# A change to a kernel

A Trainium2 kernel in raw Bass. Each change is traced through the code before it is run; then its result is given, and at the end why.

## The inputs

From the reference program:

~~~python
D_MODEL = 1024
BATCH = 1
SEQ = 1024
DEPTH = 2
N_MIXERS = 2
N_ATTN_LAYERS = (DEPTH + 1) // 2
N_MLSTM_LAYERS = DEPTH // 2
ATTN_HEADS = 16
ATTN_HEAD_DIM = D_MODEL // ATTN_HEADS
DILATION_PATTERNS = ((128, 1), (512, 4), (2048, 16))
N_GROUPS = len(DILATION_PATTERNS)
ATTN_GROUP_WIDTH = ATTN_HEADS * ATTN_HEAD_DIM
ATTN_IN_WIDTH = 3 * N_GROUPS * ATTN_GROUP_WIDTH
REL_BUCKETS = 32
REL_MAX_DISTANCE = 2048
MLSTM_HEADS = 4
MLSTM_V_DIM = D_MODEL // MLSTM_HEADS
MLSTM_QK_DIM = MLSTM_V_DIM // 2
MLSTM_CHUNK = 64
CONV_WIDTH = 4
MLSTM_QK_WIDTH = 2 * MLSTM_HEADS * MLSTM_QK_DIM
MLSTM_VW = MLSTM_HEADS * MLSTM_V_DIM
MLSTM_IN_WIDTH = MLSTM_QK_WIDTH + MLSTM_VW + D_MODEL + 2 * MLSTM_HEADS
D_FF = 4 * D_MODEL
EPS = 1e-6
kernel_name = "hybrid_dilated_attn_mlstm_trunk"
_drawn_inputs = setup_inputs
def setup_inputs(seed: int = 0) -> dict:
    key = jax.random.key(seed)
    ks = jax.random.split(key, 20)
    f32 = jnp.float32
    res_scale = (2.0 * DEPTH) ** -0.5
    nrm = lambda k, shape, sc: jax.random.normal(k, shape, f32) * sc
    f_bias = jnp.linspace(3.0, 6.0, MLSTM_HEADS, dtype=f32)
    gate_bias = jnp.concatenate([
        nrm(ks[9], (N_MLSTM_LAYERS, MLSTM_HEADS), 0.1),
        f_bias[None] + nrm(ks[10], (N_MLSTM_LAYERS, MLSTM_HEADS), 0.1)], axis=-1)
    return {
        "x": nrm(ks[0], (BATCH, SEQ, D_MODEL), 1.0),
        "mixer_norm": 1.0 + nrm(ks[1], (DEPTH, D_MODEL), 0.02),
        "mlp_norm": 1.0 + nrm(ks[2], (DEPTH, D_MODEL), 0.02),
        "rel_bias": nrm(ks[3], (REL_BUCKETS, N_GROUPS, ATTN_HEADS), 0.5),
        "attn_w_in": nrm(ks[4], (N_ATTN_LAYERS, D_MODEL, ATTN_IN_WIDTH), D_MODEL ** -0.5),
        "attn_q_gain": 1.0 + nrm(ks[5], (N_ATTN_LAYERS, N_GROUPS, ATTN_HEAD_DIM), 0.02),
        "attn_k_gain": 1.0 + nrm(ks[6], (N_ATTN_LAYERS, N_GROUPS, ATTN_HEAD_DIM), 0.02),
        "attn_w_out": nrm(ks[7], (N_ATTN_LAYERS, ATTN_GROUP_WIDTH, D_MODEL), ATTN_GROUP_WIDTH ** -0.5 * res_scale),
        "mlstm_w_in": nrm(ks[8], (N_MLSTM_LAYERS, D_MODEL, MLSTM_IN_WIDTH), D_MODEL ** -0.5),
        "mlstm_gate_bias": gate_bias,
        "mlstm_conv_w": nrm(ks[11], (N_MLSTM_LAYERS, CONV_WIDTH, MLSTM_QK_WIDTH), CONV_WIDTH ** -0.5),
        "mlstm_conv_b": nrm(ks[12], (N_MLSTM_LAYERS, MLSTM_QK_WIDTH), 0.02),
        "mlstm_out_gain": 1.0 + nrm(ks[13], (N_MLSTM_LAYERS, MLSTM_HEADS, MLSTM_V_DIM), 0.02),
        "mlstm_w_out": nrm(ks[14], (N_MLSTM_LAYERS, MLSTM_VW, D_MODEL), MLSTM_VW ** -0.5 * res_scale),
        "mlp_w_in": nrm(ks[15], (DEPTH, D_MODEL, D_FF), D_MODEL ** -0.5),
        "mlp_w_out": nrm(ks[16], (DEPTH, D_FF, D_MODEL), D_FF ** -0.5 * res_scale),
    }
def setup_inputs(seed=0):
    import zlib
    import numpy as np
    out = dict(_drawn_inputs(seed))
    spreads = {}
    factors = {'mixer_norm': 7.587,
     'mlp_norm': 3.364,
     'attn_q_gain': 8.0,
     'attn_k_gain': 8.0,
     'mlstm_conv_b': 200.0,
     'mlstm_out_gain': 186.36}
    for name, (base, spread) in spreads.items():
        noise = np.random.default_rng([zlib.crc32(name.encode()), seed]).standard_normal(out[name].shape)
        drawn = base * np.exp(spread * noise) if base else spread * noise
        out[name] = __import__('jax').numpy.asarray(drawn.astype(out[name].dtype))
    for name, factor in factors.items():
        out[name] = (out[name] * factor).astype(out[name].dtype)
    return out
~~~

## The kernel

This version passes the check below. Parts that the changes do not touch are left out, as marked.

~~~python
import math
from contextlib import ExitStack, contextmanager
import numpy as np
import concourse.bass as bass
from concourse import mybir
F32 = mybir.dt.float32
F32R = mybir.dt.float32r
ALU = mybir.AluOpType
ACT = mybir.ActivationFunctionType
AX = mybir.AxisListType
P = 128
DM = 1024
SEQ = 1024
KT = DM // P
TT = SEQ // P
HALF = 512
# ... lines 17 to 20 left out
HD = DM // HEADS
PAIRS = HEADS // 2
SECTIONS = PAIRS * NG
# ... lines 24 to 27 left out
MH = 4
DK = 128
DV = 256
CHUNKS = SEQ // P
DFF = 4 * DM
FCH = DFF // DM
# ... lines 34 to 48 left out
def split_matmul(pe, out, a_hi, a_lo, b_hi, b_lo, first, last):
    pe.matmul(out, a_hi, b_hi, start=first, stop=False)
    pe.matmul(out, a_hi, b_lo, start=False, stop=False)
    return pe.matmul(out, a_lo, b_hi, start=False, stop=last)
# ... lines 53 to 101 left out
        self.bias = [sb(f"bias{g}", [P, 2, 2 * P if g < 2 else P]) for g in range(NG)]
# ... lines 103 to 116 left out
        self.stream = WeightStream(nc, ctx, self.sem_of(nc), "first", [w_out[n] for n in range(KT)])
# ... lines 118 to 140 left out
def attention_phase(nc, ones, ident, buffers, first, banks, total, norm_gain, hT_hi, hT_lo, x_dram, x_rows, rel_bias, onehot, wqkv,
                    q_gain, k_gain, bias_dram, yT_dram):
    with ExitStack() as ctx:
# ... lines 144 to 146 left out
        w_hi, w_lo = (buffers.w0[0], buffers.w1[0]), (buffers.w0[1], buffers.w1[1])
# ... lines 148 to 159 left out
        bias = buffers.bias
# ... lines 161 to 184 left out
        part = sb("part", [64, NG, 2, 16])
        den = sb("den", [64, 2, 16])
        share = sb("share", [64, NG, 2, 16])
        ps_qk, ps_t, ps_s, ps_p, ps_o = banks[0:2], banks[3], banks[4:6], banks[6], banks[7]
        ps_bias = [ps_p, ps_o, ps_s[0]]
        stat_dram = nc.dram_tensor("stat_dram", [NG, 2, 2, SEQ], F32, kind="Internal").ap()
        v_dram = nc.dram_tensor("v_dram", [2, SEQ, P], F32, kind="Internal").ap()
# ... lines 192 to 197 left out
        scored, p_turned, pv_done = sem("scored"), sem("p_turned"), sem("pv_done")
# ... lines 199 to 383 left out
        def _(pe):
            def step(st, j):
# ... lines 386 to 455 left out
                def scores():
                    if has_unit(st, j, 0) and j % units_at_once((st - 1) % NG) == 0:
                        sec, head = unit(st, j, 0)
                        g, sp_ = sec % NG, sec % 2
                        if j == 0:
                            pe.wait_ge(turn_hi, T)
                            pe.wait_ge(turn_lo, T)
                        if has_unit(st, j, 1):
                            pe.wait_ge(exp_done, U)
                        for u in range(head, head + units_at_once(g)):
                            k0 = (u - 1) * P if has_prev(g, u) else u * P
                            for h in range(2):
                                rows = slice(HD * h, HD * h + HD)
                                mm = split_matmul(pe, unit_scores(h, g, u),
                                                  qk_hi[rows, sp_, 0, u * P:(u + 1) * P], qk_lo[rows, sp_, 0, u * P:(u + 1) * P],
                                                  qk_hi[rows, sp_, 1, k0:(u + 1) * P], qk_lo[rows, sp_, 1, k0:(u + 1) * P],
                                                  True, True)
                            mm.then_inc(scored, 1)
                def project(outputs, ks):
                    for k in ks:
                        pe.wait_ge(y_lo_done, k + 1)
                        for i in outputs:
# ... lines 478 to 494 left out
                            mm = split_matmul(pe, banks[i][:], wk_hi, wk_lo, y_hi[:, k, c0:c0 + HALF], y_lo[:, k, c0:c0 + HALF],
# ... lines 496 to 529 left out
        def _(act):
# ... lines 531 to 547 left out
            def step(st, j):
# ... lines 549 to 552 left out
                def exponentials():
                    if has_unit(st, j, 1):
# ... lines 555 to 560 left out
                        for h in range(2):
                            a = act.activation(prob[:, u % 2, h, c0:2 * P], unit_scores(h, g, u), ACT.Exp,
                                               bias=neg_max[:, sp_, h * TT + u:h * TT + u + 1],
                                               accum_out=stat[:, sp_, (2 + h) * TT + u:(2 + h) * TT + u + 1])
                        a.then_inc(exp_done, 1)
                def turned_tiles():
                    if 1 <= T <= TT * SECTIONS:
# ... lines 568 to 570 left out
                        for a in range(2):
                            ins = act.activation(perm_dest(qk_hi[:, sec % 2, a, :], g, t * P, P),
# ... lines 573 to 655 left out
        def _(dve):
# ... lines 657 to 680 left out
            def step(st, j):
# ... lines 682 to 706 left out
                def turned_tiles():
# ... lines 708 to 715 left out
                    if 1 <= T <= TT * SECTIONS:
# ... lines 717 to 719 left out
                        for a in range(2):
                            ins = dve.scalar_tensor_tensor(
# ... lines 722 to 782 left out
            def merge_step(st, j):
                if st >= 4 and (st - 4) % NG == 0:
# ... lines 785 to 795 left out
                    if j == 2:
# ... lines 797 to 803 left out
                        for g in range(NG):
                            ins = dve.tensor_tensor(nat(diff[:, g], g), m[g], nat(top[:], g), ALU.subtract)
                        ins.then_inc(diff_done, 1)
                    if j == 4:
# ... lines 808 to 817 left out
                        for g in range(NG):
                            ins = dve.tensor_tensor(share[:, g], grown[:, g], den[:], ALU.mult)
# ... lines 820 to 887 left out
class WeightStream:
    RAW = 2
    def __init__(self, nc, ctx, sem, name, pieces, done_at=None, begun=0):
        self.pieces, self.done_at, self.begun = pieces, done_at, begun
        self.raw = ctx.enter_context(nc.sbuf_tensor(f"{name}_raw", [P, self.RAW, DM], F32))
        self.hi = ctx.enter_context(nc.sbuf_tensor(f"{name}_w_hi", [P, 2, DM], F32R))
        self.lo = ctx.enter_context(nc.sbuf_tensor(f"{name}_w_lo", [P, 2, DM], F32R))
# ... lines 895 to 900 left out
    def high(self, act, n):
# ... lines 902 to 907 left out
        act.copy(self.hi[:, n % 2, :], self.raw[:, n % self.RAW, :]).then_inc(self.hi_done, 1)
    def low(self, pool, n):
        pool.wait_ge(self.hi_done, n + 1)
        pool.tensor_tensor(self.lo[:, n % 2, :], self.raw[:, n % self.RAW, :], self.hi[:, n % 2, :].bitcast(F32),
                           ALU.subtract).then_inc(self.lo_done, 1)
    def ready(self, pe, n):
        pe.wait_ge(self.lo_done, n + 1)
    def block(self, n, k):
        cols = slice(k * P, (k + 1) * P)
        return self.hi[:, n % 2, cols], self.lo[:, n % 2, cols]
    def row(self, n, kk):
        cols = slice(kk * HALF, (kk + 1) * HALF)
        return self.hi[:, n % 2, cols], self.lo[:, n % 2, cols]
CONV = 4
LINE_PAD = 24
PAD_COLS = SEQ + 56
QK_PIECES = 2 * MH
VO_CHUNKS = 4
VO_PIECES = 4 * VO_CHUNKS
# ... lines 927 to 933 stand in the diff
    def __init__(self, nc, ctx):
        sb = lambda n, s, d=F32: ctx.enter_context(nc.sbuf_tensor(f"plan_{n}", s, d))
        per_head = lambda n, d=F32: sb(n, [P, CHUNKS, MH], d)
        self.neg_A, self.inter, self.floor = per_head("neg_A"), per_head("inter"), per_head("floor")
        self.decay, self.key_w = per_head("decay"), per_head("key_w")
        self.a_hi, self.a_lo = per_head("a_hi", F32R), per_head("a_lo", F32R)
        self.mask = sb("mask", [P, MH, P], F32R)
        self.ones, self.ident = sb("ones", [P, P], F32R), sb("ident", [P, P], F32R)
class Mixer:
    def __init__(self, nc, ctx, qk, v1, gates, plan, og_dram, gate_w, gate_bias, conv_w, conv_b):
        sb = lambda n, s, d=F32: ctx.enter_context(nc.sbuf_tensor(f"mi_{n}", s, d))
        per_head = lambda n: sb(n, [P, CHUNKS, MH])
        CH = CHUNKS * MH
        self.qk, self.v1, self.gates, self.plan, self.og_dram = qk, v1, gates, plan, og_dram
# ... lines 948 to 950 left out
        self.size, self.low, self.log_f = per_head("size"), per_head("low"), per_head("log_f")
        self.b_sum, self.b_last, self.a = per_head("b_sum"), per_head("b_last"), per_head("a")
        self.run_max, self.a_max, self.A = per_head("run_max"), per_head("a_max"), per_head("A")
        self.m_before = sb("m_before", [P, CHUNKS + 1, MH])
# ... lines 955 to 960 left out
        self.cw = sb("cw", [P, QK_PIECES, CONV])
        self.cb = sb("cb", [P, QK_PIECES])
# ... lines 963 to 967 left out
class MlstmCell:
    def __init__(self, nc, ident, plan, qk, v1, og_dram):
        self.ident, self.plan, self.qk, self.v1, self.og_dram = ident, plan, qk, v1, og_dram
        with ExitStack() as below:
            sb = lambda n, s, d=F32: below.enter_context(nc.sbuf_tensor(f"mc_{n}", s, d))
            sb("hold", [P, CELL_HOLD])
            self.spread_hi, self.spread_lo = sb("spread_hi", [P, 2, MH, P], F32R), sb("spread_lo", [P, 2, MH, P], F32R)
            self.num = sb("num", [P, 3, MH, VW])
            self.carried = sb("carried", [P, 2, VW])
            self.junk = sb("junk", [P, DV])
            self.r_den, self.sums = sb("r_den", [P, 2, MH]), sb("sums", [P, 2, MH])
# ... lines 979 to 984 stand in the diff
            sb("right_hold", [P, SEQ])
            self.yT = sb("yT", [P, KT, SEQ])
            self.og = sb("og", [P, 2, DM])
            self.state = sb("state", [P, MH, VW])
    def begin(self, sem, banks, total, rstd):
        self.E = total[:].rearrange("p (c h s) -> p c h s", c=2, h=MH)
        self.kw = rstd[:].rearrange("p (c h s) -> p c h s", c=2, h=MH)
        self.ps_in, self.ps_s, self.ps_k, self.ps_w = [banks[0], banks[3]], banks[1], banks[2], banks[4]
        self.ps_st, self.ps_d = [banks[5], banks[6]], banks[7]
        self.ps_row = [self.ps_in[0], self.ps_in[1]] + [self.ps_s] * (CHUNKS - 2)
        self.ps_y = [self.ps_w, self.ps_k]
        self.og_in = [sem(f"mc_og_in{i}") for i in range(2)]
        self.built, self.spread_done, self.rows_mm = sem("mc_built"), sem("mc_spread_done"), sem("mc_rows_mm")
        self.E_done, self.scored, self.k_turned, self.W_done, self.W_turned = sem("mc_E_done"), sem("mc_scored"), sem("mc_k_turned"), sem("mc_W_done"), sem("mc_W_turned")
        self.WT_done, self.kw_done, self.within, self.from_state, self.grown = sem("mc_WT_done"), sem("mc_kw_done"), sem("mc_within"), sem("mc_from_state"), sem("mc_grown")
        self.carried_done, self.num_done, self.state_done = sem("mc_carried_done"), sem("mc_num_done"), sem("mc_state_done")
        self.den_step, self.meaned, self.factored = sem("mc_den_step"), sem("mc_meaned"), sem("mc_factored")
        self.table, self.summed, self.root = sem("mc_table"), sem("mc_summed"), sem("mc_root")
        self.y_done, self.y_turned, self.y_kept = sem("mc_y_done"), sem("mc_y_turned"), sem("mc_y_kept")
    def sync(self, sp):
        for c in range(CHUNKS):
            if c >= 2:
# ... lines 1007 to 1022 stand in the diff
        pool.memset(self.minus_half[:], -0.5).then_inc(self.built, 1)
        pool.memset(self.sums[:], 0.0).then_inc(self.built, 1)
        pool.wait_ge(self.built, 3)
        spread(2)
        for c in range(CHUNKS + 1):
            if c + 3 < CHUNKS:
                if c >= 2:
                    pool.wait_ge(self.y_done, MH * (c - 1))
                else:
                    pool.wait_ge(self.num_done, MH * c + 2)
                spread(c + 3)
            if c >= 1:
                pool.wait_ge(self.meaned, c)
# ... lines 1036 to 1052 stand in the diff
            if n >= 2:
                act.wait_ge(self.num_done, n - 1)
            act.activation(self.carried[:, n % 2, :], self.ps_st[n % 2][:, 0:VW], ACT.Copy,
                           scale=self.plan.inter[:, c, h:h + 1]).then_inc(self.carried_done, 1)
        def square_sum(c, h):
            if h == 0:
# ... lines 1059 to 1061 left out
            if h or c:
                act.wait_ge(self.summed, MH * c + h)
            act.activation(self.junk[:], self.num[:, c % 3, h, 0:DV], ACT.Square, scale=self.r_den[:, c % 2, h:h + 1],
                           accum_out=self.sums[:, c % 2, h:h + 1]).then_inc(self.summed, 1)
        def keep_y(c, part):
            act.wait_ge(self.y_turned, 2 * c + part + 1)
# ... lines 1068 to 1078 stand in the diff
                square_sum(c - 1, 0)
                square_sum(c - 1, 1)
            carry(c, 1)
# ... lines 1082 to 1100 stand in the diff
            keep_y(c, 0)
            keep_y(c, 1)
    def vector(self, dve):
        def weigh_scores(c):
            dve.wait_ge(self.scored, c + 1)
            dve.wait_ge(self.E_done, MH * (c + 1))
            if c >= 1:
                dve.wait_ge(self.W_turned, c)
            dve.tensor_tensor(self.W[:], self.ps_s[:].rearrange("p (h s) -> p h s", h=MH), self.E[:, c % 2], ALU.mult).then_inc(self.W_done, 1)
        def weigh_keys(c):
            dve.wait_ge(self.k_turned, c + 1)
            if c >= 2:
                dve.wait_ge(self.grown, MH * (c - 1))
            dve.tensor_tensor(self.kw[:, c % 2], self.ps_k[:].rearrange("p (h s) -> p h s", h=MH),
                              self.plan.key_w[:, c, :].rearrange("p (h o) -> p h o", o=1).to_broadcast([P, MH, P]), ALU.mult)\
                .then_inc(self.kw_done, 1)
        def head(c, h):
# ... lines 1118 to 1127 left out
            dve.scalar_tensor_tensor(self.state[:, h, :], self.state[:, h, :], self.plan.decay[:, c, h:h + 1], self.ps_d[:, 0:VW],
                                     ALU.mult, ALU.add).then_inc(self.state_done, 1)
        def denominators(c):
# ... lines 1131 to 1135 left out
            dve.scalar_tensor_tensor(r, den, -1.0, self.plan.floor[:, c, :], ALU.mult, ALU.max).then_inc(self.den_step, 1)
# ... lines 1137 to 1140 left out
        def mean_squares(c):
            dve.wait_ge(self.summed, MH * (c + 1))
            dve.tensor_scalar(self.sums[:, c % 2], self.sums[:, c % 2], 1.0 / DV, EPS, ALU.mult, ALU.add).then_inc(self.meaned, 1)
        def factors(c):
# ... lines 1145 to 1147 left out
            dve.tensor_tensor(self.factor[:], self.r_den[:, c % 2], self.rms[:], ALU.mult).then_inc(self.factored, 1)
        def outputs(c, heads):
            dve.wait_ge(self.factored, c + 1)
            dve.wait_ge(self.og_in[c % 2], 16 * (c // 2 + 1))
            for h in heads:
                if c >= 1:
# ... lines 1154 to 1165 stand in the diff
            head(c, 1)
            if c >= 2:
                outputs(c - 2, (2, 3))
            head(c, 2)
            head(c, 3)
            denominators(c)
            if c + 2 < CHUNKS:
                weigh_scores(c + 2)
            if c >= 1:
                mean_squares(c - 1)
            if c + 2 < CHUNKS:
                weigh_keys(c + 2)
        factors(CHUNKS - 2)
        outputs(CHUNKS - 2, range(MH))
# ... lines 1180 to 1221 stand in the diff
                pe.wait_ge(self.carried_done, n - 1)
            if c >= 1:
                pe.wait_ge(self.state_done, n - MH + 1)
            pe.matmul(self.ps_st[n % 2][:, 0:VW], self.qk[:, h, c * P:(c + 1) * P], self.state[:, h, :], start=True, stop=True)\
                .then_inc(self.from_state, 1)
            pe.wait_ge(self.WT_done, c + 1)
            if n >= 2:
                pe.wait_ge(self.num_done, n - 1)
            else:
                pe.wait_ge(self.E_done, MH * (n + 1))
            pe.matmul(self.ps_in[n % 2][:, 0:VW], self.WT[:, h, :], self.v1[:, c, h, :], start=True, stop=True).then_inc(self.within, 1)
            pe.wait_ge(self.kw_done, c + 1)
# ... lines 1234 to 1236 left out
        def turn_y(c, part):
            pe.wait_ge(self.y_done, MH * c + 2 * part + 2)
            if part == 0:
                pe.wait_ge(self.WT_done, min(c + 3, CHUNKS))
            else:
                pe.wait_ge(self.kw_done, min(c + 4, CHUNKS))
            if c:
                pe.wait_ge(self.y_kept, 2 * (c - 1) + part + 1)
            for j in range(4):
# ... lines 1246 to 1271 stand in the diff
                turn_y(c - 2, 0)
            if c < CHUNKS:
                head(c, 2)
# ... lines 1275 to 1282 stand in the diff
            sb("squared", [P, HALF]), sb("squares", [P, 2, HALF]))
def dense_block(nc, name, xT, total, rstd, ones, ident, hT_hi, hT_lo, hid, w_out, yT, first, banks, y_gain,
                w1, w2, mlp_gain, vo_qk_pieces, mix, cell, out_dram):
    with ExitStack() as ctx:
        sb = lambda n, s, d=F32: ctx.enter_context(nc.sbuf_tensor(f"{name}_{n}", s, d))
        begun = first is not None
        sem = ctx.enter_context(phase_semaphores(nc, f"{name}_", first.sems if begun else ()))
        mixes = mix is not None
        plan = mix.plan if mixes else None
        CH = CHUNKS * MH
        flat = lambda t: t[:].rearrange("p c h -> p (c h)")
        MLP0 = KT
        MIX0 = KT + 2 * KT * FCH
# ... lines 1296 to 1327 left out
        product, freed, tile_mm = sem("product"), sem("freed"), sem("tile_mm")
# ... lines 1329 to 1348 left out
        if begun:
            stream, gain, ps = first.stream, first.gain, banks
            stream.pieces, stream.done_at, stream.begun = pieces, piece_done, EARLY
        else:
            stream = WeightStream(nc, ctx, sem, name, pieces, piece_done)
            gain = sb("gain", [P, 2, KT])
            y_gain_sb = sb("y_gain", [P, KT])
            ps = [ctx.enter_context(nc.psum_tensor(f"{name}_ps{i}", [P, HALF], F32)) for i in range(8)]
# ... lines 1357 to 1365 left out
        conved, silu_done, q_scaled = sem("conved"), sem("silu_done"), sem("q_scaled")
        v_done, sig_done = sem("v_done"), sem("sig_done")
        const_set, gate_size, gate_lut, log_f_done = sem("const_set"), sem("gate_size"), sem("gate_lut"), sem("log_f_done")
        a_done, run_done, chain, plan_ready, plan_exps = sem("a_done"), sem("run_done"), sem("chain"), sem("plan_ready"), sem("plan_exps")
# ... lines 1370 to 1385 left out
        def _(sp):
            def store_gates(c):
                for t in range(TT):
# ... lines 1389 to 1391 left out
                    sp.dma_start(mix.og_dram[t, :, half_cols(c - VO_CHUNKS // 2)], mix.og_slot[slot]).then_inc(og_out[slot], 16)
# ... lines 1393 to 1397 left out
            for n in range(EARLY + 2 if begun else 2, len(pieces)):
                if mixes and n == MIX0 - 2:
# ... lines 1400 to 1403 left out
                    sp.dma_start(mix.gb[:], mix.gate_bias.to_broadcast([P, 2 * MH])).then_inc(small_in, 16)
# ... lines 1405 to 1408 left out
            if mixes:
                store_gates(VO_CHUNKS - 1)
                for i in range(OG_SLOTS):
                    sp.wait_ge(og_out[i], 16 * len(range(i, TT * VO_CHUNKS // 2, OG_SLOTS)))
# ... lines 1413 to 1420 left out
        def _(pool):
            for n in range(EARLY if begun else 0, MIX0):
                stream.low(pool, n)
            if mixes:
                stream.low(pool, MIX0)
                stream.low(pool, MIX0 + 1)
# ... lines 1427 to 1429 left out
                pool.memset(mix.upto[:], 1.0).then_inc(const_set, 1)
                pool.memset(mix.below[:], 0.0).then_inc(const_set, 1)
                pool.memset(mix.m_before[:, 0, :], 0.0).then_inc(const_set, 1)
                pool.wait_ge(const_set, 3)
                pool.affine_select(out=mix.upto[:], in_=mix.upto[:], compare_op=ALU.is_ge, fill=0.0, base=0,
                                   pattern=[[1, P]], channel_multiplier=-1).then_inc(const_set, 1)
                pool.affine_select(out=mix.below[:], in_=mix.below[:], compare_op=ALU.is_ge, fill=MASKED, base=0,
                                   pattern=[[-1, P]], channel_multiplier=1).then_inc(const_set, 1)
                pool.wait_ge(g_hi_done, 1)
# ... lines 1439 to 1446 stand in the diff
            def final_tile(stage, m):
                d, half = final_output(stage, m)
                cols = half_cols(half)
                count = 2 * KT * stage + m
                act.wait_ge(freed, read(final_key(stage, m)))
                act.activation(hT_hi[:, d, cols], xT[:, d, cols], ACT.Copy, scale=gain[:, stage, d:d + 1]).then_inc(h_hi_done, 1)
                if count >= 2:
                    act.wait_ge(x_summed, count - 1)
                act.activation(squares[:, m % 2], xT[:, d, cols], ACT.Square).then_inc(x_squared, 1)
# ... lines 1456 to 1462 left out
            if begun:
                stream.high(act, EARLY)
                stream.high(act, EARLY + 1)
                for m, i in enumerate(outs):
# ... lines 1467 to 1498 left out
            act.copy(mix.g_hi[:], mix.g_raw[:]).then_inc(g_hi_done, 1)
            for n in range(QK_PIECES):
# ... lines 1501 to 1504 left out
                act.activation(mix.qk[:, n, :], total[:], ACT.Silu, bias=mix.cb[:, n:n + 1]).then_inc(silu_done, 1)
                if n == 1:
                    act.wait_ge(const_set, 5)
                    act.copy(plan.mask[:], mix.below[:].rearrange("p (o s) -> p o s", o=1).to_broadcast([P, MH, P])).then_inc(const_set, 1)
                    act.copy(plan.ones[:], ones[:]).then_inc(const_set, 1)
                    act.copy(plan.ident[:], ident[:]).then_inc(const_set, 1)
                if n == 2:
                    act.wait_ge(gate_size, 1)
                    act.activation(mix.size[:], mix.size[:], ACT.Exp, scale=-1.0).then_inc(gate_lut, 1)
                if n == 3:
                    act.wait_ge(gate_size, 2)
                    act.activation(mix.size[:], mix.size[:], ACT.Ln).then_inc(gate_lut, 1)
            for n in range(VO_PIECES):
                c = n // 4
                gated = n % 4 == 3 and c >= VO_CHUNKS // 2
                if not gated:
                    stream.high(act, MIX0 + QK_PIECES + n + 2)
                if n == 1:
                    act.wait_ge(plan_ready, 1)
                    act.activation(plan.inter[:], plan.inter[:], ACT.Exp).then_inc(plan_exps, 1)
                    act.activation(plan.floor[:], plan.floor[:], ACT.Exp, scale=-1.0).then_inc(plan_exps, 1)
                    act.activation(plan.decay[:], plan.decay[:], ACT.Exp).then_inc(plan_exps, 1)
                    act.activation(plan.key_w[:], plan.key_w[:], ACT.Exp).then_inc(plan_exps, 1)
                if gated:
                    act.wait_ge(rstd_done, 5)
                    for t in range(TT):
                        m = TT * (c - VO_CHUNKS // 2) + t
                        slot = m % OG_SLOTS
                        act.wait_ge(tile_mm, TT * c + t + 1)
                        if m >= OG_SLOTS:
# ... lines 1535 to 1540 stand in the diff
        def _(dve):
            def mean(stage, half):
                dve.wait_ge(product, produced(("mean", stage, half)))
                if half < 2:
                    dve.tensor_scalar(rstd[:, half_cols(half)], bank(("mean", stage, half))[:], 1.0 / DM, EPS, ALU.mult, ALU.add)\
                        .then_inc(freed, 1)
                else:
                    dve.tensor_scalar(mix.rcol[:], bank(("mean", stage, half))[:, 0:TT], 1.0 / DM, EPS, ALU.mult, ALU.add)\
                        .then_inc(freed, 1)
            def factors(stage):
# ... lines 1551 to 1553 left out
                for half in range(parts):
                    dve.wait_ge(root_done, 2 * stage + half + 1)
                    part = rstd[:, half_cols(half)] if half < 2 else mix.rcol[:]
                    dve.reciprocal(part, part).then_inc(rstd_done, 1)
# ... lines 1558 to 1563 left out
            def sum_tile(stage, m):
                d, half = final_output(stage, m)
                cols = half_cols(half)
# ... lines 1567 to 1569 left out
                dve.scalar_tensor_tensor(hT_lo[:, d, cols], xT[:, d, cols], gain[:, stage, d:d + 1],
                                         hT_hi[:, d, cols].bitcast(F32), ALU.mult, ALU.subtract).then_inc(h_lo_done, 1)
                dve.wait_ge(x_squared, count + 1)
                if d == 0:
                    dve.tensor_copy(total[:, cols], squares[:, m % 2]).then_inc(x_summed, 1)
                else:
                    dve.wait_ge(x_summed, count if again else count - 1)
                    dve.tensor_tensor(total[:, cols], total[:, cols], squares[:, m % 2], ALU.add).then_inc(x_summed, 1)
            if not begun:
                dve.wait_ge(gain_in, 32)
                for k in range(KT):
                    dve.wait_ge(y_hi_done, k + 1)
                    dve.scalar_tensor_tensor(hid_lo[:, k, :], yT[:, k, :], y_gain_sb[:, k:k + 1], hid_hi[:, k, :].bitcast(F32),
                                             ALU.mult, ALU.subtract).then_inc(y_lo_done, 1)
# ... lines 1584 to 1589 left out
            for c in range(FCH):
                for q in range(2 * KT):
                    if c == 0 and q == 0:
                        factors(0)
                    for half in range(2):
                        key = ("mlp", c, q, half)
                        cols = half_cols(half)
# ... lines 1597 to 1728 left out
        def _(pe):
            def means(stage):
# ... lines 1731 to 1735 left out
                if stage == 1:
                    key = ("mean", 1, 2)
                    wait_bank(pe, key)
                    for t in range(TT):
                        mm = pe.matmul(bank(key)[:, t:t + 1], total[:, t * P:(t + 1) * P], ones[:, 0:1], start=True, stop=True)
                    mm.then_inc(product, 1)
            for i in outs:
                n, half = divmod(i, 2)
                key = ("out", n, half)
                cols = half_cols(half)
                if begun and i < PROJECTED:
                    mm = split_matmul(pe, bank(key)[:], first.w7_hi[:, n, :], first.w7_lo[:, n, :],
                                      hid_hi[:, KT - 1, cols], hid_lo[:, KT - 1, cols], False, True)
                else:
# ... lines 1750 to 1752 left out
                    for k in range(KT):
                        if not begun and i == 0:
                            pe.wait_ge(y_lo_done, k + 1)
                        w_hi, w_lo = stream.block(n, k)
                        mm = split_matmul(pe, bank(key)[:], w_hi, w_lo, hid_hi[:, k, cols], hid_lo[:, k, cols], k == 0, k == KT - 1)
                mm.then_inc(product, 1)
            for c in range(FCH):
                for q in range(2 * KT):
# ... lines 1761 to 1763 left out
                    for half in range(2):
                        key = ("mlp", c, q, half)
                        wait_bank(pe, key)
                        for k in range(KT):
# ... lines 1768 to 1771 left out
                            w_hi, w_lo = stream.block(n, k)
                            mm = split_matmul(pe, bank(key)[:], w_hi, w_lo, src_hi[:, k, half_cols(half)], src_lo[:, k, half_cols(half)],
# ... lines 1774 to 1779 left out
            for n in range(QK_PIECES):
                stream.ready(pe, MIX0 + n)
                for half in range(2):
                    key = ("qk", n, half)
                    wait_bank(pe, key)
                    for k in range(KT):
                        if n == 0:
                            wait_h(pe, 1, k, half)
                        w_hi, w_lo = stream.block(MIX0 + n, k)
                        mm = split_matmul(pe, bank(key)[:], w_hi, w_lo, hT_hi[:, k, half_cols(half)], hT_lo[:, k, half_cols(half)],
                                          k == 0, k == KT - 1)
                    mm.then_inc(product, 1)
                if n == 0:
                    means(1)
                if n == 1:
                    pe.wait_ge(g_lo_done, 1)
                    for half in range(2):
                        key = ("gate", half)
                        wait_bank(pe, key)
                        for k in range(KT):
                            mm = split_matmul(pe, bank(key)[0:2 * MH, :], mix.g_hi[:, k, :], mix.g_lo[:, k, :],
                                              hT_hi[:, k, half_cols(half)], hT_lo[:, k, half_cols(half)], k == 0, k == KT - 1)
                        mm.then_inc(product, 1)
                if n == 2:
# ... lines 1804 to 1806 left out
                    for t in range(TT):
                        mm = pe.transpose(bank(key)[:, t * 2 * MH:(t + 1) * 2 * MH], mix.gT[:, t * P:(t + 1) * P],
                                          ident[0:2 * MH, 0:2 * MH])
                    mm.then_inc(product, 1)
                if n == 5:
# ... lines 1812 to 1814 left out
                    pe.wait_ge(const_set, 5)
                    pe.matmul(bank(key)[:, 0:CH], mix.upto[:], flat(mix.log_f), start=True, stop=True)
                    pe.matmul(bank(key)[:, CH:2 * CH], ones[:], flat(mix.log_f), start=True, stop=True).then_inc(product, 1)
                if n == 6:
                    key = ("a_turned",)
                    wait_bank(pe, key)
                    pe.wait_ge(a_done, 1)
                    pe.transpose(bank(key)[0:CH, 0:P], flat(mix.a), ident[:]).then_inc(product, 1)
                if n == 7:
                    key = ("run_back",)
                    wait_bank(pe, key)
# ... lines 1826 to 1857 stand in the diff
@contextmanager
def split_hidden(nc, name):
    with nc.sbuf_tensor(f"{name}_hT_hi", [P, KT, SEQ], F32R) as hi, nc.sbuf_tensor(f"{name}_hT_lo", [P, KT, SEQ], F32R) as lo:
        yield hi, lo
def trunk(nc, xT_in, x_rows, mixer_gain, mlp_gain, rel_bias, onehot, wqkv, q_gain, k_gain, attn_wo, qk_pieces, vo_pieces,
          gate_w, gate_bias, conv_w, conv_b, out_gain, mlstm_wo, w1, w2, out):
# ... lines 1864 to 1866 left out
    with ExitStack() as ctx:
        ones = ctx.enter_context(nc.sbuf_tensor("ones", [P, P], F32))
        ident = ctx.enter_context(nc.sbuf_tensor("ident", [P, P], F32))
        ctx.enter_context(nc.sbuf_tensor("line_pad", [P, LINE_PAD], F32, side="right"))
        total = ctx.enter_context(nc.sbuf_tensor("total", [P, SEQ], F32, side="right"))
        buffers = AttentionBuffers()
        with ExitStack() as below:
            buffers.below_x(nc, below)
        xT = ctx.enter_context(nc.sbuf_tensor("xT", [P, KT, SEQ], F32, side="right"))
        with ExitStack() as cell:
            gates = cell.enter_context(nc.sbuf_tensor("mlstm_gates", [P, TT, 2 * MH], F32))
# ... lines 1878 to 1881 left out
            qk = cell.enter_context(nc.sbuf_tensor("mlstm_qk", [P, QK_PIECES, SEQ], F32))
            v1 = cell.enter_context(nc.sbuf_tensor("mlstm_v1", [P, TT, MH, VW], F32))
            plan = CellPlan(nc, cell)
            with ExitStack() as dense:
# ... lines 1886 to 1890 left out
                banks = [dense.enter_context(nc.psum_tensor(n, [P, HALF], F32))
# ... lines 1892 to 1894 left out
                rstd = dense.enter_context(nc.sbuf_tensor("first_rstd", [P, SEQ], F32, side="right"))
                hT_lo = dense.enter_context(nc.sbuf_tensor("first_hT_lo", [P, KT, SEQ], F32R, side="right"))
                hT_hi = dense.enter_context(nc.sbuf_tensor("first_hT_hi", [P, KT, SEQ], F32R, side="right"))
# ... lines 1898 to 1900 left out
        hT_lo = ctx.enter_context(nc.sbuf_tensor("second_hT_lo", [P, KT, SEQ], F32R, side="right"))
        hT_hi = ctx.enter_context(nc.sbuf_tensor("second_hT_hi", [P, KT, SEQ], F32R, side="right"))
        rstd = ctx.enter_context(nc.sbuf_tensor("second_rstd", [P, SEQ], F32, side="right"))
        ctx.enter_context(nc.sbuf_tensor("second_lead", [P, 64], F32))
# ... lines 1905 to 1946 left out
~~~

## The check

Each version is built for the chip and then run in the instruction-level simulator with its race detector on. The run must end, and the outputs must be finite and agree with the reference within bounds. A version can fail by a data race, a semaphore race, a deadlock, NaN or inf, wrong values, a read of memory that it has not written, or a refusal by the build. The simulator fills memory that was never written with NaN and refuses most reads of bytes that still belong to an earlier tile.

## Change 1, to the kernel above

~~~diff
--- before.py
+++ after.py
@@ -927,7 +927,7 @@
 VW = DV + 1
 OG_SLOTS = 6
 CELL_HOLD = 4480
-CELL_SMALL_PAD = 128
+CELL_SMALL_PAD = 192
 def half_cols(half):
     return slice(half * HALF, (half + 1) * HALF)
 class CellPlan:
@@ -979,6 +979,8 @@
             self.rms, self.factor, self.minus_half = sb("rms", [P, MH]), sb("factor", [P, MH]), sb("minus_half", [P, MH])
             sb("small_pad", [P, CELL_SMALL_PAD])
             self.W, self.WT = sb("W", [P, MH, P]), sb("WT", [P, MH, P])
+            with ExitStack() as under:
+                self.spread0 = under.enter_context(nc.sbuf_tensor("mc_spread0", [P, 2, MH, P], F32R))
             self.y = sb("y", [P, DM])
         with ExitStack() as below:
             sb = lambda n, s: below.enter_context(nc.sbuf_tensor(f"mc_{n}", s, F32, side="right"))
@@ -1007,16 +1009,20 @@
                 sp.wait_ge(self.og_in[c % 2], 16 * (c // 2))
                 sp.wait_ge(self.y_done, MH * (c - 1))
             sp.dma_start(self.og[:, c % 2, :], self.og_dram[c]).then_inc(self.og_in[c % 2], 16)
+    def first_spread(self, pool):
+        for i, part in enumerate((self.plan.a_hi, self.plan.a_lo)):
+            ins = pool.tensor_tensor(self.spread0[:, i], self.ident[:].rearrange("p (o s) -> p o s", o=1).to_broadcast([P, MH, P]),
+                                     part[:, 0, :].bitcast(F32).rearrange("p (h o) -> p h o", o=1).to_broadcast([P, MH, P]), ALU.mult)
+        ins.then_inc(self.spread_done, 1)
     def gpsimd(self, pool, products_done, products):
         def spread(c):
-            if c >= 2:
+            if c >= 3:
                 pool.wait_ge(self.rows_mm, c - 1)
             for part, out in ((self.plan.a_hi, self.spread_hi), (self.plan.a_lo, self.spread_lo)):
                 ins = pool.tensor_tensor(out[:, c % 2], self.ident[:].rearrange("p (o s) -> p o s", o=1).to_broadcast([P, MH, P]),
                                          part[:, c, :].bitcast(F32).rearrange("p (h o) -> p h o", o=1).to_broadcast([P, MH, P]),
                                          ALU.mult)
             ins.then_inc(self.spread_done, 1)
-        spread(0)
         spread(1)
         pool.wait_ge(products_done, products)
         pool.memset(self.state[:], 0.0).then_inc(self.built, 1)
@@ -1036,17 +1042,21 @@
                 if c >= 2:
                     pool.wait_ge(self.factored, c - 1)
                 pool.tensor_tensor(self.rms[:], self.sums[:, (c - 1) % 2], self.minus_half[:], ALU.pow).then_inc(self.root, 1)
+    def key_weights(self, act, c, heads):
+        act.wait_ge(self.rows_mm, c + 1)
+        if c >= 2:
+            act.wait_ge(self.W_done, c - 1)
+        for h in heads:
+            act.activation(self.E[:, c % 2, h, :], self.ps_row[c][:, h * P:(h + 1) * P], ACT.Exp, bias=self.plan.neg_A[:, c, h:h + 1])\
+               .then_inc(self.E_done, 1)
+    def turned_weights(self, act, c):
+        act.wait_ge(self.W_turned, c + 1)
+        act.copy(self.WT[:], (self.ps_w if c else self.ps_s)[:].rearrange("p (h s) -> p h s", h=MH)).then_inc(self.WT_done, 1)
+    def first_weights(self, act, dead):
+        self.key_weights(act, 0, range(MH))
+        act.activation(dead, self.plan.neg_A[:, 0, 0:1], ACT.Sigmoid).then_inc(self.table, 1)
+        self.turned_weights(act, 0)
     def scalar(self, act):
-        def key_weights(c, heads):
-            act.wait_ge(self.rows_mm, c + 1)
-            if c >= 2:
-                act.wait_ge(self.W_done, c - 1)
-            for h in heads:
-                act.activation(self.E[:, c % 2, h, :], self.ps_row[c][:, h * P:(h + 1) * P], ACT.Exp, bias=self.plan.neg_A[:, c, h:h + 1])\
-                   .then_inc(self.E_done, 1)
-        def turned_weights(c):
-            act.wait_ge(self.W_turned, c + 1)
-            act.copy(self.WT[:], self.ps_w[:].rearrange("p (h s) -> p h s", h=MH)).then_inc(self.WT_done, 1)
         def carry(c, h):
             n = MH * c + h
             act.wait_ge(self.from_state, n + 1)
@@ -1068,11 +1078,9 @@
             act.copy(self.yT[:, 4 * part:4 * part + 4, c * P:(c + 1) * P],
                      self.ps_y[part][:].rearrange("p (k t) -> p k t", k=4)).then_inc(self.y_kept, 1)
         act.activation(self.junk[:, 0:1], self.plan.neg_A[:, 0, 0:1], ACT.Exp).then_inc(self.table, 1)
-        act.wait_ge(self.table, 1)
+        act.wait_ge(self.table, 2)
         act.wait_ge(self.built, 3)
-        key_weights(0, range(MH))
-        key_weights(1, range(MH))
-        turned_weights(0)
+        self.key_weights(act, 1, range(MH))
         for c in range(CHUNKS):
             carry(c, 0)
             if c >= 1:
@@ -1082,19 +1090,19 @@
             if c >= 1:
                 square_sum(c - 1, 2)
             if c + 2 < CHUNKS:
-                key_weights(c + 2, range(0, 2))
+                self.key_weights(act, c + 2, range(0, 2))
             carry(c, 2)
             if c >= 2:
                 keep_y(c - 2, 0)
             carry(c, 3)
             if c + 2 < CHUNKS:
-                key_weights(c + 2, range(2, MH))
+                self.key_weights(act, c + 2, range(2, MH))
             if c >= 1:
                 square_sum(c - 1, 3)
             if c >= 2:
                 keep_y(c - 2, 1)
             if c + 1 < CHUNKS:
-                turned_weights(c + 1)
+                self.turned_weights(act, c + 1)
         for h in range(MH):
             square_sum(CHUNKS - 1, h)
         for c in range(CHUNKS - 2, CHUNKS):
@@ -1154,12 +1162,14 @@
                     dve.wait_ge(self.y_turned, 2 * c - 1 + h // 2)
                 dve.scalar_tensor_tensor(self.y[:, h * DV:(h + 1) * DV], self.num[:, c % 3, h, 0:DV], self.factor[:, h:h + 1],
                                          self.og[:, c % 2, h * DV:(h + 1) * DV], ALU.mult, ALU.mult).then_inc(self.y_done, 1)
+        weigh_scores(0)
+        weigh_keys(0)
         dve.wait_ge(self.built, 3)
-        for c in range(2):
-            weigh_scores(c)
-            weigh_keys(c)
+        weigh_scores(1)
         for c in range(CHUNKS):
             head(c, 0)
+            if c == 0:
+                weigh_keys(1)
             if c >= 2:
                 factors(c - 2)
                 outputs(c - 2, (0, 1))
@@ -1180,42 +1190,44 @@
         mean_squares(CHUNKS - 1)
         factors(CHUNKS - 1)
         outputs(CHUNKS - 1, range(MH))
+    def rows(self, pe, c):
+        pe.wait_ge(self.spread_done, c + 1)
+        if c >= 2:
+            pe.wait_ge(self.W_done, c)
+        flat = lambda t: t.rearrange("p h s -> p (h s)")
+        pe.matmul(self.ps_row[c][:], self.plan.ident[:], flat(self.plan.mask[:]), start=True, stop=False)
+        hi, lo = (self.spread_hi[:, c % 2], self.spread_lo[:, c % 2]) if c else (self.spread0[:, 0], self.spread0[:, 1])
+        pe.matmul(self.ps_row[c][:], self.plan.ones[:], flat(hi), start=False, stop=False)
+        pe.matmul(self.ps_row[c][:], self.plan.ones[:], flat(lo), start=False, stop=True).then_inc(self.rows_mm, 1)
+    def scores(self, pe, c):
+        cols = slice(c * P, (c + 1) * P)
+        if c >= 1:
+            pe.wait_ge(self.W_done, c)
+        if c >= 2:
+            pe.wait_ge(self.E_done, MH * (c + 1))
+        for h in range(MH):
+            mm = pe.matmul(self.ps_s[:, h * P:(h + 1) * P], self.qk[:, h, cols], self.qk[:, MH + h, cols], start=True, stop=True)
+        mm.then_inc(self.scored, 1)
+    def keys(self, pe, c):
+        cols = slice(c * P, (c + 1) * P)
+        if c >= 1:
+            pe.wait_ge(self.kw_done, c)
+        if c >= 4:
+            pe.wait_ge(self.y_kept, 2 * (c - 4) + 2)
+        for h in range(MH):
+            mm = pe.transpose(self.ps_k[:, h * P:(h + 1) * P], self.qk[:, MH + h, cols], self.ident[:])
+        mm.then_inc(self.k_turned, 1)
+    def turn_weights(self, pe, c):
+        pe.wait_ge(self.W_done, c + 1)
+        if c >= 1:
+            pe.wait_ge(self.WT_done, c)
+        if c >= 3:
+            pe.wait_ge(self.y_kept, 2 * (c - 3) + 1)
+        out = self.ps_w if c else self.ps_s
+        for h in range(MH):
+            mm = pe.transpose(out[:, h * P:(h + 1) * P], self.W[:, h, :], self.ident[:])
+        mm.then_inc(self.W_turned, 1)
     def tensor(self, pe, bank_read):
-        def rows(c):
-            pe.wait_ge(self.spread_done, c + 1)
-            if c >= 2:
-                pe.wait_ge(self.W_done, c)
-            flat = lambda t: t.rearrange("p h s -> p (h s)")
-            pe.matmul(self.ps_row[c][:], self.plan.ident[:], flat(self.plan.mask[:]), start=True, stop=False)
-            pe.matmul(self.ps_row[c][:], self.plan.ones[:], flat(self.spread_hi[:, c % 2]), start=False, stop=False)
-            pe.matmul(self.ps_row[c][:], self.plan.ones[:], flat(self.spread_lo[:, c % 2]), start=False, stop=True).then_inc(self.rows_mm, 1)
-        def scores(c):
-            cols = slice(c * P, (c + 1) * P)
-            if c >= 1:
-                pe.wait_ge(self.W_done, c)
-            if c >= 2:
-                pe.wait_ge(self.E_done, MH * (c + 1))
-            for h in range(MH):
-                mm = pe.matmul(self.ps_s[:, h * P:(h + 1) * P], self.qk[:, h, cols], self.qk[:, MH + h, cols], start=True, stop=True)
-            mm.then_inc(self.scored, 1)
-        def keys(c):
-            cols = slice(c * P, (c + 1) * P)
-            if c >= 1:
-                pe.wait_ge(self.kw_done, c)
-            if c >= 4:
-                pe.wait_ge(self.y_kept, 2 * (c - 4) + 2)
-            for h in range(MH):
-                mm = pe.transpose(self.ps_k[:, h * P:(h + 1) * P], self.qk[:, MH + h, cols], self.ident[:])
-            mm.then_inc(self.k_turned, 1)
-        def turn_weights(c):
-            pe.wait_ge(self.W_done, c + 1)
-            if c >= 1:
-                pe.wait_ge(self.WT_done, c)
-            if c >= 3:
-                pe.wait_ge(self.y_kept, 2 * (c - 3) + 1)
-            for h in range(MH):
-                mm = pe.transpose(self.ps_w[:, h * P:(h + 1) * P], self.W[:, h, :], self.ident[:])
-            mm.then_inc(self.W_turned, 1)
         def head(c, h):
             n = MH * c + h
             if n >= 2:
@@ -1246,26 +1258,22 @@
                 f = 4 * part + j
                 mm = pe.transpose(self.ps_y[part][:, j * P:(j + 1) * P], self.y[:, f * P:(f + 1) * P], self.ident[:])
             mm.then_inc(self.y_turned, 1)
-        bank_read(0)
-        rows(0)
         bank_read(1)
-        scores(0)
+        self.scores(pe, 1)
         bank_read(2)
-        keys(0)
+        self.keys(pe, 1)
         bank_read(3)
-        rows(1)
+        self.rows(pe, 1)
         pe.wait_ge(self.built, 3)
-        bank_read(4)
-        turn_weights(0)
         bank_read(7)
         for c in range(CHUNKS + 2):
-            if c + 1 < CHUNKS:
-                scores(c + 1)
-                keys(c + 1)
+            if 1 <= c and c + 1 < CHUNKS:
+                self.scores(pe, c + 1)
+                self.keys(pe, c + 1)
             if c < CHUNKS:
                 head(c, 0)
-            if c + 2 < CHUNKS:
-                rows(c + 2)
+            if 1 <= c and c + 2 < CHUNKS:
+                self.rows(pe, c + 2)
             if c < CHUNKS:
                 head(c, 1)
             if c >= 2:
@@ -1275,8 +1283,10 @@
                 head(c, 3)
             if c >= 2:
                 turn_y(c - 2, 1)
+            if c == 0:
+                self.rows(pe, 2)
             if c + 1 < CHUNKS:
-                turn_weights(c + 1)
+                self.turn_weights(pe, c + 1)
 def hidden_buffers(nc, ctx, name):
     sb = lambda n, s, d=F32: ctx.enter_context(nc.sbuf_tensor(f"{name}_{n}", s, d))
     return (sb("hid_hi", [P, KT, SEQ], F32R), sb("hid_lo", [P, KT, SEQ], F32R), sb("positive", [P, 2, HALF]),
@@ -1439,8 +1449,10 @@
                 pool.tensor_tensor(mix.g_lo[:], mix.g_raw[:], mix.g_hi[:].bitcast(F32), ALU.subtract).then_inc(g_lo_done, 1)
                 for n in range(MIX0 + 2, len(pieces)):
                     stream.low(pool, n)
+                    if n == MIX0 + QK_PIECES + 4:
+                        pool.wait_ge(a_done, 3)
+                        cell.first_spread(pool)
                 pool.wait_ge(stream.lo_done, len(pieces))
-                pool.wait_ge(a_done, 3)
                 cell.gpsimd(pool, tile_mm, TT * VO_CHUNKS)
         @block.scalar
         def _(act):
@@ -1535,6 +1547,8 @@
                             act.wait_ge(og_out[slot], 16 * (m // OG_SLOTS))
                         act.activation(mix.og_slot[slot], ps[t][:], ACT.Sigmoid, scale=mix.rcol[:, t:t + 1]).then_inc(sig_done, 1)
                     stream.high(act, MIX0 + QK_PIECES + n + 2)
+                    if c == VO_CHUNKS - 2:
+                        cell.first_weights(act, mix.size[:, 0, 0:1])
             act.wait_ge(plan_exps, 4)
             cell.scalar(act)
         @block.vector
@@ -1826,32 +1840,55 @@
                     pe.wait_ge(run_done, 2)
                     pe.transpose(bank(key)[:, 0:CH], mix.run_turned[:], ident[0:CH, 0:CH])
                     pe.matmul(bank(key)[:, CH:2 * CH], mix.top_turned[:], ident[0:CH, 0:CH], start=True, stop=True).then_inc(product, 1)
+            def vo_product(c, n, kk, t):
+                k = 2 * (n % 4) + kk
+                w_hi, w_lo = stream.row(MIX0 + QK_PIECES + n, kk)
+                cols = slice(t * P, (t + 1) * P)
+                mm = split_matmul(pe, ps[t][:], hT_hi[:, k, cols], hT_lo[:, k, cols], w_hi, w_lo, k == 0, k == KT - 1)
+                if k == KT - 1:
+                    mm.then_inc(tile_mm, 1)
+                return mm
+            def gates_read(c, t):
+                pe.wait_ge(sig_done, TT * (c - VO_CHUNKS // 2) + t + 1)
+            last = VO_CHUNKS - 1
             for n in range(VO_PIECES):
                 c = n // 4
-                piece = MIX0 + QK_PIECES + n
-                stream.ready(pe, piece)
+                stream.ready(pe, MIX0 + QK_PIECES + n)
                 for kk in range(2):
-                    k = 2 * (n % 4) + kk
-                    w_hi, w_lo = stream.row(piece, kk)
+                    if n == 4 * last and kk == 0:
+                        pe.wait_ge(const_set, 8)
+                        pe.wait_ge(silu_done, QK_PIECES)
+                        pe.wait_ge(q_scaled, MH)
+                        gates_read(last - 1, 0)
+                        cell.rows(pe, 0)
+                        gates_read(last - 1, 1)
+                        cell.scores(pe, 0)
+                        gates_read(last - 1, 2)
+                        cell.keys(pe, 0)
+                        for t in range(3, TT):
+                            gates_read(last - 1, t)
+                            vo_product(c, n, kk, t)
+                        cell.turn_weights(pe, 0)
+                        pe.wait_ge(cell.E_done, MH)
+                        vo_product(c, n, kk, 0)
+                        pe.wait_ge(cell.kw_done, 1)
+                        vo_product(c, n, kk, 2)
+                        pe.wait_ge(cell.WT_done, 1)
+                        mm = vo_product(c, n, kk, 1)
+                        continue
                     for t in range(TT):
-                        if k == 0:
+                        if n % 4 == 0 and kk == 0:
                             if c == 0:
                                 pe.wait_ge(freed, read(users[t]))
                             elif c <= VO_CHUNKS // 2:
                                 pe.wait_ge(v_done, TT * (c - 1) + t + 1)
                             else:
-                                pe.wait_ge(sig_done, TT * (c - 1 - VO_CHUNKS // 2) + t + 1)
-                        cols = slice(t * P, (t + 1) * P)
-                        mm = split_matmul(pe, ps[t][:], hT_hi[:, k, cols], hT_lo[:, k, cols], w_hi, w_lo, k == 0, k == KT - 1)
-                        if k == KT - 1:
-                            mm.then_inc(tile_mm, 1)
+                                gates_read(c - 1, t)
+                        mm = vo_product(c, n, kk, t)
                 if n % 4 != 3:
                     mm.then_inc(product, 1)
             def bank_read(t):
-                pe.wait_ge(sig_done, TT * (VO_CHUNKS // 2 - 1) + t + 1)
-            pe.wait_ge(const_set, 8)
-            pe.wait_ge(silu_done, QK_PIECES)
-            pe.wait_ge(q_scaled, MH)
+                gates_read(last, t)
             pe.wait_ge(v_done, TT * VO_CHUNKS // 2)
             pe.wait_ge(zeroed, 2)
             cell.tensor(pe, bank_read)
~~~

### Trace

1. Hunks in order.
 - `CELL_SMALL_PAD` goes from 128 to 192, which moves `W`, `WT` and `y` by 256 B. `mc_spread0` (4096 B) is allocated and released, so `y` takes its bytes.
 - `first_spread` is new on Pool. `spread(0)` leaves `gpsimd`, and the `rows_mm` wait in `spread` starts at c=3.
 - `key_weights` and `turned_weights` become methods, and `WT` for chunk 0 is read from `ps_s`. `first_weights` is new on ACT. `table` is awaited at 2.
 - DVE runs `weigh_scores(0)` and `weigh_keys(0)` before `built`, then `weigh_scores(1)`. `weigh_keys(1)` follows `head(0, 0)`.
 - `rows`, `scores`, `keys` and `turn_weights` become PE methods. In `tensor`, `scores(1)`, `keys(1)` and `rows(1)` precede the loop, and `rows(2)` moves behind `head(0, 3)`.
 - Pool calls `first_spread` at piece MIX0+QK_PIECES+4, and ACT calls `first_weights` at the gated piece n=11.
 - The PE value/gate loop places chunk 0's cell work inside n=12, kk=0.

2. Space: where do `W` and `spread0` fall? Suppose small tiles are padded to 32 B. From `spread_hi`, the sizes are 8192 (the spread pair), 12352 (`num`), 2080 (`carried`), 1024 (`junk`), five slots of 32, then 768. The total is 24576 B, exactly three 8192 B stream buffers (raw, hi, lo). This suggests `W` now starts just past the stream. The stream's base and the tenants beyond it are left out, so an overlap cannot be shown or excluded.

3. `spread0` and `y` share bytes. `spread0` is read by PE in `rows(0)`. `y` is first written by `outputs(0, ...)`, which DVE reaches at c=2. That write waits on `factored`, which follows `num_done`, `within` and the `E_done` waits, and those follow `rows_mm` 1. The reuse is ordered.

4. Pool: `first_spread` follows `a_done` 3 and raises `spread_done` to 1; `spread(1)` raises it to 2. `spread(2)` writes slot 0 of `spread_hi`, which nobody has used, so it needs no wait. `spread(3)` rewrites slot 1 after `rows_mm` >= 2, which is `rows(1)`. The counts agree with `pe.wait_ge(self.spread_done, c + 1)`.

5. The early part on PE at n=12.
 - `rows(0)` writes bank 0 after `gates_read(2, 0)`, so `sig_done` >= 1. `scores(0)` writes bank 1 after 2. `keys(0)` writes bank 2 after 3.
 - Tiles 3 to 7 go ahead, each after its own read.
 - `turn_weights(0)` waits for `W_done` 1 and overwrites bank 1, whose scores DVE has read by then.
 - Tile 0 waits for `E_done` 4, tile 2 for `kw_done` 1, and tile 1 for `WT_done` 1.

 Each bank is free before its `start=True` product, which clears its has_written bits. `mm` is reassigned at kk=1, so `product` is incremented from t=7.

6. Does that part block itself? ACT at n=11 issues the eight sigmoids, then `stream.high` for value/gate piece 13, then `first_weights`, which waits for `rows_mm` 1. PE needs piece 12, whose high part ACT issued at n=10. DVE's `weigh_scores(0)` needs `scored` 1 and `E_done` 4, both available. ACT then copies `WT`. This completes, provided that DVE's left-out earlier work has no late wait.

7. `table`: the Sigmoid raises it to 1 and the Exp in `scalar` to 2, both on ACT's FIFO queue, and `wait_ge(self.table, 2)` matches. `dead` is an element of `mix.size`, last needed for the log gate long before.

8. Cell start on PE: `scores(1)` (`W_done` 1, bank 1), `keys(1)` (`kw_done` 1, bank 2) and `rows(1)` (`spread_done` 2, bank 3 after `bank_read(3)`). ACT's `key_weights(1)` raises `E_done` to 8. DVE's `weigh_scores(1)` needs `scored` 2, `E_done` 8 and `W_turned` 1, and gives `W_done` 2. Nothing blocks here.

9. First loop trip, c=0. The orders are:
 - PE: `head(0,0)`, `head(0,1)`, `head(0,2)`, `head(0,3)`, `rows(2)`, `turn_weights(1)`.
 - ACT: `carry(0,0)`, `carry(0,1)`, `self.key_weights(act, c + 2, range(0, 2))`, `carry(0,2)`, `carry(0,3)`.
 - DVE: `head(0,0)`, `weigh_keys(1)`, `head(0,1)`, `head(0,2)`, `head(0,3)`.

 `key_weights(2)` begins with `act.wait_ge(self.rows_mm, 3)`. Before the change, `rows(2)` stood after `head(0, 0)`. Now it stands after `head(0, 3)`. Can PE finish `head(0, 3)` while ACT is held in front of `carry(0, 2)`?

10. PE `head(0,2)`, n=2: it needs `carried_done` 1 and `num_done` 1, both from head 0. Its `ps_d` product needs head 1's state update, for which DVE needs `carry(0,1)`, which has been issued. It passes.

11. PE `head(0,3)`, n=3: `from_state` needs `carried_done` >= 2, which is met. `within` needs `num_done` >= 2, which is met by DVE `head(0,1)`. Its last product goes into `ps_d`, the single bank 7, of which DVE reads `self.ps_d[:, 0:VW]` for every head. That product's own wait is in left-out lines. The bank still holds head 2's product until DVE's state update 2 has read it, and none of the printed waits protects that read. A version without a race must therefore wait there for that read, most directly with `state_done` 3.

12. Who gives `state_done` 3? DVE's `head(0,2)` does, in the last instruction of `head`. The `num` sum of the same head comes earlier in `head`, in left-out lines. It combines `ps_in` with `carried[:, 0]`, written by `carry(0,2)`, and ACT's reuse wait on `num_done` shows that `num` is what consumes it. The DVE queue is strict FIFO, so the state update cannot pass a blocked sum. `carried_done` 3 comes only from `carry(0,2)`, which stands behind `key_weights(2)` on ACT.

13. The circle: PE `head(0,3)` waits for DVE's state 2; DVE `head(0,2)` waits for ACT's `carry(0,2)`; ACT waits for `rows_mm` 3; `rows(2)` is behind `head(0,3)` on PE. At the stop `rows_mm` is 2, `carried_done` 2 and `state_done` 2. No other call increments `rows_mm`, and Pool's `spread(2)` has already supplied its operand, so Pool cannot break it. In later trips `rows(c+2)` follows `head(c,0)` as before; only c=0 is affected.

14. Remaining places: `rows(2)` itself would be legal there (`W_done` 2), and `turn_weights(1)` follows it with `WT_done` 1. `weigh_keys(1)` behind `head(0,0)` needs only `k_turned` 2, already issued. The new operands are SBUF for Pool and PSUM only for ACT, DVE and PE, so the engine rules hold.

15. Weighing: the early work is guarded bank by bank. The placement of `W`, `WT` and `spread0` remains open because the neighbours are unseen. The circle of step 13 holds on every schedule, resting only on two left-out waits that the single `ps_d` bank and the use of `carried` require. The forecast is a deadlock in the first trip of the cell loop.

Verdict before the run: it deadlocks (chance of passing: 8 in 100).

### Result

The version deadlocked.

~~~text
DeadlockException: Deadlock detected!
simulate(): machine quiescent with 9 timeline(s) still parked — deadlock:
  Core 0: PE waits for DVE, DVE waits for ACT, ACT waits for PE.
  Core 0: PE is stuck at I-30269 (Matmult, kernel.py:1248): first_mc_state_done (Sem163) is 2 and must be >= 3. DVE I-24868 (TensorScalarPtr, kernel.py:1136) would add 1, but comes 2 instructions after I-24865, where DVE is stuck; 29 more instructions would add to it.
  Core 0: DVE is stuck at I-24865 (EventSemaphore, just before kernel.py:1131): first_mc_carried_done (Sem161) is 2 and must be >= 3. ACT I-23335 (Activation, kernel.py:1065) would add 1, but comes 4 instructions after I-23330, where ACT is stuck; 29 more instructions would add to it.
  Core 0: ACT is stuck at I-23330 (EventSemaphore, just before kernel.py:1050): first_mc_rows_mm (Sem150) is 2 and must be >= 3. PE I-30274 (Matmult, kernel.py:1201) would add 1, but comes 4 instructions after I-30269, where PE is stuck; 5 more instructions would add to it.
  Core 0: SP is stuck at I-22422 (DMACopy, kernel.py:1011): first_mc_y_done (Sem170) is 0 and must be >= 4. DVE I-24936 (TensorScalarPtr, kernel.py:1163) would add 1, but comes 43 instructions after I-24865, where DVE is stuck; 31 more instructions would add to it.
  Core 0: PL is stuck at I-22655 (EventSemaphore, just before kernel.py:1022): first_mc_num_done (Sem162) is 2 and must be >= 6. DVE I-24866 (TensorTensor, kernel.py:1131) would add 1, but comes 1 instruction after I-24865, where DVE is stuck; 29 more instructions would add to it.
~~~

## Trying a fix

Step 13 has this circle: PE needs `state_done` 3 (at 2), DVE `carried_done` 3 (at 2), ACT `rows_mm` 3 (at 2). The change set it off by placing `rows(2)` behind `head(0, 3)`. It must precede `head(0, 2)`; after `head(0, 0)`, the other trips' place serves.

~~~diff
--- before.py
+++ after.py
@@ -1273,5 +1273,5 @@
             if c < CHUNKS:
                 head(c, 0)
-            if 1 <= c and c + 2 < CHUNKS:
+            if c + 2 < CHUNKS:
                 self.rows(pe, c + 2)
             if c < CHUNKS:
@@ -1284,6 +1284,4 @@
             if c >= 2:
                 turn_y(c - 2, 1)
-            if c == 0:
-                self.rows(pe, 2)
             if c + 1 < CHUNKS:
                 self.turn_weights(pe, c + 1)
~~~

`rows(2)` needs `spread_done` 3, which Pool's unguarded `spread(2)` gives, and `W_done` 2, which DVE gives before `head(0, 0)`. Bank 1 is then free, and ACT reaches `carry(0, 2)`. Every count stays the same. What remains is a race or an overlap of `W`, `WT` or `spread0` with unseen neighbours, which the deadlock could have hidden; the printed guards look complete, so a pass is likely. Chance of passing: 84 in 100.

The patched version passed the check.

The run confirms that the circle is gone and that the check finds no further fault behind it; the patched version was not run on a chip. The patch cures the fault and gives up only the later place of `rows(2)`. "It must precede `head(0, 2)`" is too strict: PE passes `head(0, 2)` by step 10, so with ACT's order unchanged `rows(2)` must precede the last product of `head(0, 3)`, and directly behind `head(0, 2)` is another place.

## Why change 1 failed

The passing kernel issued `rows(c + 2)` right after `head(c, 0)`, before any need of `carry(0, 2)`. A wait can be met only if its producer does not queue, on its own in-order engine, behind work that needs what follows the wait.

The rule comes from the message's wait chain and the code. The Trainium skill's PSUM page makes the ACT and DVE queues strict FIFO and completes matmuls in program order, so a chip would hang too (not run).

The trace in hindsight. Steps 9 to 13 decided it and hold. Steps 11 and 12 rested on left-out lines of `head`: the wait for `state_done` 3 inferred from the single `ps_d` bank, and the `carried_done` 3 wait ahead of the state update. The message shows both. Step 13's remark that Pool cannot break the circle also holds, since Pool is parked later, on `num_done` 6. Step 2's doubt about where `W`, `WT` and `spread0` fall is not answered by the deadlock. The patched version has the same allocations and passed, so it settles that doubt for the simulator. Step 7's claim about the last use of `mix.size` leaned on unseen lines.

To carry over. When a producer's block is moved later on one in-order engine, list every wait on its semaphore on the other engines. For every trip in which it moved, check that nothing now ahead of the moved block needs work queued behind such a wait.
